# A change to a kernel

A Trainium2 kernel in raw Bass. Each change is traced through the code before it is run; then its result is given, and at the end why.

## The inputs

From the reference program:

~~~python
D_MODEL = 2048
BATCH = 1
SEQ = 256
DEPTH = 2
N_MIXERS = 2
N_HEADS = 16
HEAD_DIM = D_MODEL // N_HEADS
ATTN_WIDTH = N_HEADS * HEAD_DIM
MOBA_BLOCK = 256
MOBA_TOPK = 3
Q_CHUNK = 8
ROPE_THETA = 10000.0
CONV_WIDTH = D_MODEL
CONV_K = 31
RMS_EPS = 1e-6
LN_EPS = 1e-5
NEG = -1e30
N_ATTN_LAYERS = (DEPTH + 1) // 2
N_CONV_LAYERS = DEPTH // 2
kernel_name = "hybrid_moba_conformer_sandwich"
_drawn_inputs = setup_inputs
def setup_inputs(seed: int = 0) -> dict:
    key = jax.random.key(seed)
    ks = jax.random.split(key, 16)
    f32 = jnp.float32
    nrm = lambda k, shape, scale: jax.random.normal(k, shape, f32) * scale
    return {
        "x": nrm(ks[0], (BATCH, SEQ, D_MODEL), 1.0),
        "pre_norm_g": 1.0 + nrm(ks[1], (DEPTH, D_MODEL), 0.05),
        "post_norm_g": 1.0 + nrm(ks[2], (DEPTH, D_MODEL), 0.05),
        "attn_w_in": nrm(ks[3], (N_ATTN_LAYERS, D_MODEL, 4 * ATTN_WIDTH), D_MODEL ** -0.5),
        "attn_w_out": nrm(ks[4], (N_ATTN_LAYERS, ATTN_WIDTH, D_MODEL), ATTN_WIDTH ** -0.5),
        "conv_w_in": nrm(ks[5], (N_CONV_LAYERS, D_MODEL, 3 * CONV_WIDTH), D_MODEL ** -0.5),
        "conv_b_in": nrm(ks[6], (N_CONV_LAYERS, 2 * CONV_WIDTH), 0.02),
        "conv_w_dw": nrm(ks[7], (N_CONV_LAYERS, CONV_K, CONV_WIDTH), CONV_K ** -0.5),
        "conv_b_dw": nrm(ks[8], (N_CONV_LAYERS, CONV_WIDTH), 0.02),
        "conv_ln_g": 1.0 + nrm(ks[9], (N_CONV_LAYERS, CONV_WIDTH), 0.05),
        "conv_ln_b": nrm(ks[10], (N_CONV_LAYERS, CONV_WIDTH), 0.02),
        "conv_w_out": nrm(ks[11], (N_CONV_LAYERS, CONV_WIDTH, D_MODEL), CONV_WIDTH ** -0.5),
        "conv_b_out": nrm(ks[12], (N_CONV_LAYERS, D_MODEL), 0.02),
    }
def setup_inputs(seed=0):
    import zlib
    import numpy as np
    out = dict(_drawn_inputs(seed))
    spreads = {}
    factors = {'conv_b_in': 4.332, 'conv_ln_b': 4.847}
    for name, (base, spread) in spreads.items():
        noise = np.random.default_rng([zlib.crc32(name.encode()), seed]).standard_normal(out[name].shape)
        drawn = base * np.exp(spread * noise) if base else spread * noise
        out[name] = __import__('jax').numpy.asarray(drawn.astype(out[name].dtype))
    for name, factor in factors.items():
        out[name] = (out[name] * factor).astype(out[name].dtype)
    return out
~~~

## The kernel

This version passes the check below. Parts that the changes do not touch are left out, as marked.

~~~python
import numpy as np
from contextlib import ExitStack
import concourse.bass as bass
from concourse import mybir
P = 128
SEQ = 256
D = 2048
MT = SEQ // P
KT = D // P
NCOL = 512
SL_K = 2
SLICES = KT // SL_K
RING = 4
LOADS = 4
G = 4
NG = D // NCOL
# ... lines 17 to 20 left out
SCALE = float(P) ** -0.5
# ... lines 22 to 26 left out
S_Z = S_AG + 2 * NG * SLICES
S_OUT1 = S_Z + NG * SLICES
V_PRE0, V_PRE1, V_BA, V_BG, V_BDW, V_LNG, V_LNB = range(0, 7 * KT, KT)
NPRE = 2 * KT
NVEC = 5 * KT
ROOT_AT = 27
STAT_AT = 25
ROWS_AT = (7, 9, 11, 23)
LEAD = 2
SPLIT_AFTER = ((), (), (2,), (3,), (4, 5), (6,), (7, 8), (9,))
FINE = 2
# ... lines 38 to 44 stand in the diff
OUT1_ORDER = tuple([(n, k + i) for k in (0, 2, 4, 6) for n in (0, 1) for i in (0, 1)]
                   + [(n, i) for n in (2, 3) for i in range(SLICES)])
OUT1_LAST = (13, 15, 23, 31)
OUT1_POOL = 10
FINAL_AT = (0, 4, 8, 10)
SILU_AT = (1, 6)
OUT0_ORDER = tuple([(n, i) for n in (0, 1, 2) for i in range(6)] + [(n, i) for n in (0, 1, 2) for i in (6, 7)]
                   + [(3, i) for i in range(SLICES)])
OUT0_LAST = (19, 21, 23, 31)
# ... lines 54 to 57 left out
DW_ROWS = TAPS * KT // 4
def build(nc, x, pre_g, post_g, w_in0, w_out0, w_in1, b_in, w_dw, b_dw, ln_g, ln_b, w_out1, b_out,
# ... lines 60 to 63 left out
    with ctx:
        def sem(name):
            return ctx.enter_context(nc.semaphore(name))
        arena = ctx.enter_context(nc.sbuf_tensor("arena", [P, 207 * 256], f32))
        KB = 1024
# ... lines 69 to 77 left out
        raw = at("raw", 0, [P, LOADS, 4, NCOL])
        w_hi = at("w_hi", 32 * KB, [P, RING, SL_K, NCOL], f32r)
        w_lo = at("w_lo", 48 * KB, [P, RING, SL_K, NCOL], f32r)
        xrow = at("xrow", 64 * KB, [P, MT, D])
        A = 80 * KB
        xT_hi = at("xT_hi", A, [P, KT, SEQ], f32r)
        xT_lo = at("xT_lo", A + 16 * KB, [P, KT, SEQ], f32r)
        gpost0 = at("gpost0", A, [P, D])
        B = 112 * KB
        uT_hi = at("uT_hi", B, [P, KT, SEQ], f32r)
        uT_lo = at("uT_lo", B + 16 * KB, [P, KT, SEQ], f32r)
        c_row = at("c_row", B, [P, MT, D])
        brow = at("brow", B + 16 * KB, [P, 2 * D])
        z_row1 = at("z_row1", B + 16 * KB, [P, MT, D])
        y1 = at("y1", B, [P, MT, D])
        zT = at("zT", B, [P, KT - G, SEQ])
        gpost1 = at("gpost1", A + 16 * KB, [P, D])
        bout = at("bout", A + 24 * KB, [P, D])
        Dr = 144 * KB
        q_row = at("q_row", Dr, [P, MT, NCOL])
        k_row = at("k_row", Dr + 4 * KB, [P, MT, NCOL])
        rope_t = at("rope_t", Dr + 8 * KB, [P, MT, NCOL])
# ... lines 100 to 102 left out
        junk0 = at("junk0", Dr + 12 * KB, [P, NCOL])
        y0 = at("y0", Dr, [P, MT, D])
        ag_row = at("ag_row", Dr, [P, 2, MT, NCOL])
        sig = at("sig", Dr + 8 * KB, [P, 2, 2, SEQ])
        u_pad = at("u_pad", Dr + 12 * KB, [P, KT, UW])
        junk2 = at("junk2", B, [P, NCOL])
        yg1 = at("yg1", A, [P, MT, D])
        vT_hi = at("vT_hi", Dr, [P, KT, SEQ], f32r)
        vT_lo = at("vT_lo", Dr + 16 * KB, [P, KT, SEQ], f32r)
        C = 176 * KB
        v_row = at("v_row", C, [P, MT, NCOL])
        z_row = at("z_row", C + 4 * KB, [P, MT, NCOL])
        u_row = at("u_row", C + 8 * KB, [P, MT, NCOL])
        pT = at("pT", C + 12 * KB, [P, G, 3 * P])
        cT = at("cT", C, [P, KT, SEQ])
        uT = at("uT", C + 27 * KB, [P, G, SEQ])
        junk1 = at("junk1", C + 16 * KB, [P, NCOL])
# ... lines 120 to 136 left out
        rms = [small[:, 12 + 2 * i:14 + 2 * i] for i in range(4)]
# ... lines 138 to 146 left out
        acc = ctx.enter_context(nc.psum_tensor("acc", [P, 2, MT, NCOL], f32))
        X = [ctx.enter_context(nc.psum_tensor(f"X{i}", [P, NCOL], f32)) for i in range(4)]
# ... lines 149 to 151 left out
        w_used = [sem(f"w_used{i}") for i in range(RING)]
# ... lines 153 to 176 left out
        ssq_ready = sem("ssq_ready")
        ms_ready = sem("ms_ready")
        rms_ready = sem("rms_ready")
# ... lines 180 to 212 left out
        zT_done = sem("zT_done")
        z_turned = sem("z_turned")
        silu_ready = sem("silu_ready")
        t_ready = sem("t_ready")
        vhi_ready, vlo_ready = sem("vhi_ready"), sem("vlo_ready")
        y_ready = sem("y_ready")
        yg_ready = sem("yg_ready")
        o_ready = sem("o_ready")
# ... lines 221 to 226 stand in the diff
        def out0_bank(n, m):
            return X[2 + m][:] if n == 2 else acc[:, n % 2, m]
        block = ctx.enter_context(nc.Block())
        def cols(w):
            return w.rearrange("(t p) n -> p t n", p=P)
        def rounds(first, it, per, s):
            in_loop = first == S_AG and not isinstance(it, int)
            shift = RING if in_loop or first + s >= S_AG + RING else 0
            return it * (per // RING) + (first + s - shift) // RING + 1
        def apart(first, it, s):
            return first == S_AG and isinstance(it, int) and it == 0 and s < RING
        def hi_of(first, it, s):
            return w_first[s][0][:] if apart(first, it, s) else w_hi[:, s % RING]
        def lo_of(first, it, s):
            return w_first[s][1][:] if apart(first, it, s) else w_lo[:, s % RING]
# ... lines 242 to 245 left out
        def of_tile(t, even, pair, count):
            return (even, t // 2 + 1) if t % 2 == 0 else (pair, count)
        def loaded(first, it, per, s):
            n = it * (per // 2 // LOADS) + (first + s) // 2 // LOADS + 1
# ... lines 250 to 253 left out
        def _(sp):
            def load(first, it, per, j, w, col, k_group=None):
                u = first // 2 + j
                slot = u % LOADS
                if first or not isinstance(it, int) or it or j >= LOADS:
                    for i in (0, 1):
                        sp.wait_ge(lo_ready[(2 * u + i) % RING],
                                   rounds(first - 2 * LOADS, it, per, 2 * j + i))
                kg = j % 4 if k_group is None else k_group
                sp.dma_start(raw[:, slot], cols(w)[:, 4 * kg:4 * kg + 4, bass.ds(col, NCOL)]
                             ).then_inc(raw_ready[slot], 16)
            xv = x.rearrange("b (m p) n -> p (b m) n", p=P)
            wv = cols(w_in0[0])
            def x_load(first, last):
                c = slice(first * SEQ, (last + 1) * SEQ)
                sp.dma_start(xrow[:, :, c], xv[:, :, c]).then_inc(x_in[x_chunk(first)], 16)
            def w_load(n, first, last, done):
                k = 2 * SL_K * n
                sp.dma_start(raw[:, n, first:last + 1], wv[:, k + first:k + last + 1, 0:NCOL]).then_inc(done, 16)
            sp.dma_start(ident[:], identity).then_inc(ident_in, 16)
# ... lines 274 to 287 left out
            load(S_QKVZ, 0, 32, 4, w_in0[0], D)
            for v, rows, src in ((V_BA, 2 * KT, b_in), (V_BDW, KT, b_dw), (V_LNG, KT, ln_g), (V_LNB, KT, ln_b)):
                sp.dma_start(vec_rows[v - NPRE:v - NPRE + rows, :], src.rearrange("l (t c) -> (l t) c", c=P)
                             ).then_inc(vec_in, 16)
            sp.dma_start(cos_t[:], rope_cos).then_inc(rope_in, 16)
            sp.dma_start(sin_t[:], rope_sin).then_inc(rope_in, 16)
            sp.dma_start(mask[:], causal).then_inc(rope_in, 16)
            sp.dma_start(dw_rows[:], w_dw[0].rearrange("k (t c) -> (k t) c", c=P)
                         .rearrange("(q r) c -> r q c", r=DW_ROWS)).then_inc(dw_in, 16)
            for j in range(5, 16):
                load(S_QKVZ, 0, 32, j, w_in0[0], (j // 4) * D)
            with sp.Fori(1, NG) as g:
                for j in range(16):
                    load(S_QKVZ, g, 32, j, w_in0[0], g * NCOL + (j // 4) * D)
            for j in range(16):
                n, part = OUT0_ORDER[2 * j]
                load(S_OUT0, 0, 32, j, w_out0[0], n * NCOL, part // 2)
                if j == 3:
                    sp.wait_ge(w_used[RING - 1], rounds(S_OUT0, 0, 0, -1))
                    sp.dma_start(gpost0[:], post_g[0:1].to_broadcast([P, D])).then_inc(gpost0_in, 16)
            def pair_load(i, j):
                    u = S_AG // 2 + j
                    for r in (0, 1):
                        old = 2 * j + r - 2 * LOADS
                        if not isinstance(i, int):
                            sp.wait_ge(lo_ready[old % RING], rounds(S_AG, i, 16, old))
                        elif 0 <= old < RING:
                            sp.wait_ge(first_lo[old], 1)
                        else:
                            sp.wait_ge(lo_ready[old % RING], rounds(S_AG - 2 * LOADS, 0, 16, 2 * j + r))
                    kg = j % 4
                    for e in (0, 1):
                        sp.dma_start(raw[:, u % LOADS, :, e * SEQ:(e + 1) * SEQ],
                                     cols(w_in1[0])[:, 4 * kg:4 * kg + 4,
                                                    bass.ds(i * NCOL + (j // 4) * SEQ + e * D, SEQ)]
                                     ).then_inc(raw_ready[u % LOADS], 16)
            for j in range(8):
                pair_load(0, j)
                if j == 6:
                    sp.wait_ge(w_used[RING - 1], rounds(S_OUT0, 0, 0, 4 * SLICES - 1))
                    sp.dma_start(brow[:], b_in[0:1].to_broadcast([P, 2 * D])).then_inc(bias_in, 16)
            with sp.Fori(1, NG) as i:
                for j in range(8):
                    pair_load(i, j)
            with sp.Fori(0, NG) as n:
                for j in range(4):
                    load(S_Z, n, 8, j, w_in1[0], n * NCOL + 2 * D)
            for j in range(16):
                n, part = OUT1_ORDER[2 * j]
                load(S_OUT1, 0, 32, j, w_out1[0], n * NCOL, part // 2)
                if j == 5:
                    sp.wait_ge(w_used[RING - 1], rounds(S_OUT1, 0, 0, -1))
# ... lines 340 to 352 stand in the diff
                par = ((first + s) // SLICES) % 2
                a, rows = acc[:, par, m], slice(m * P, (m + 1) * P)
                wh, wl = hi_of(first, 0, s), lo_of(first, 0, s)
                for i in range(SL_K):
                    k = SL_K * (s % SLICES) + i
                    nc.tensor.matmul(a, hi[:, k, rows], wh[:, i], start=(k == 0), stop=False)
# ... lines 359 to 365 stand in the diff
                pe.wait_ge(lo_ready[slot], rounds(first, it, per, s))
                order = [(i, m) for i in range(SL_K) for m in range(MT)]
                for n, (i, m) in enumerate(order):
                    k = SL_K * part + i
                    rows = slice(m * P, (m + 1) * P)
                    a = banks[m][:] if banks else acc[:, par, m]
# ... lines 372 to 378 stand in the diff
                    for m in range(MT):
                        last = nc.tensor.transpose(bank[:, i * SEQ + m * P:i * SEQ + (m + 1) * P],
                                                   rows[:, m, (tile + i) * P:(tile + i + 1) * P], ident[:])
                return last
            def row_T(h, m):
                pe.wait_ge(x1_ready[m], h + 1)
                for i in range(2):
                    last = nc.tensor.transpose(X[h % 4][:, i * SEQ + m * P:i * SEQ + (m + 1) * P],
                                               xrow[:, m, (2 * h + i) * P:(2 * h + i + 1) * P], ident[:])
                last.then_inc(xT_done, 1)
            def acc_free(b):
# ... lines 390 to 394 left out
                if o >= 32:
                    pe.wait_ge(y_ready, MT * (o - 31))
            def input_T(layer, h):
# ... lines 398 to 407 left out
                if layer == 0 and h < FINE:
                    for t in (2 * h, 2 * h + 1):
                        for m in range(MT):
                            last = nc.tensor.transpose(X[t][:, m * P:(m + 1) * P], xrow[:, m, t * P:(t + 1) * P],
                                                       ident[:])
                        last.then_inc(xT_done if t % 2 else tile_T, 1)
                else:
                    pair_T(xrow, X[h % 4], 2 * h).then_inc(xT_done, 1)
            def staged_products(h):
                slot = h % RING
                n = h + 1
                passes = [(xT_hi, w_hi, ((xhi_ready, n), (hi_ready[slot], rounds(S_QKVZ, 0, 0, h)))),
                          (xT_lo, w_hi, ((xlo_ready, n),)),
                          (xT_hi, w_lo, ((lo_ready[slot], rounds(S_QKVZ, 0, 0, h)),))]
                for p, (xs, ws, needs) in enumerate(passes):
                    for which, count in needs:
                        pe.wait_ge(which, count)
                    for i in range(SL_K):
                        k = SL_K * h + i
                        for m in range(MT):
                            last = nc.tensor.matmul(acc[:, 0, m], xs[:, k, m * P:(m + 1) * P],
                                                    ws[:, slot, i], start=(k == 0 and p == 0), stop=False)
                last.then_inc(w_used[slot], 1)
            def tile_products(t):
                slot = t // 2
                n = t // 2 + 1
                passes = [(xT_hi, w_hi, (of_tile(t, tile_xhi, xhi_ready, n), of_tile(t, tile_whi, hi_ready[slot], 1))),
                          (xT_lo, w_hi, (of_tile(t, tile_xlo, xlo_ready, n),)),
                          (xT_hi, w_lo, (of_tile(t, tile_wlo, lo_ready[slot], 1),))]
                for p, (xs, ws, needs) in enumerate(passes):
                    for which, count in needs:
                        pe.wait_ge(which, count)
                    for m in range(MT):
                        last = nc.tensor.matmul(acc[:, 0, m], xs[:, t, m * P:(m + 1) * P], ws[:, slot, t % 2],
                                                start=(t == 0 and p == 0), stop=False)
                if t % 2:
                    last.then_inc(w_used[slot], 1)
# ... lines 445 to 468 left out
            nc.tensor.transpose(X[3][:, 0:NPRE], pre_rows[:], ident[0:NPRE, 0:NPRE]).then_inc(vec_T, 1)
# ... lines 470 to 516 left out
            for s in range(4 * SLICES):
                n, part = OUT0_ORDER[s]
# ... lines 519 to 522 left out
                if n == 0 and part % 2 == 0:
                    pe.wait_ge(ulo_ready, part // 2 + 1)
# ... lines 525 to 529 left out
            for s in last_slices:
                pe.wait_ge(lo_ready[s % RING], rounds(S_OUT0, 0, 0, s))
                last = row_products(S_OUT0, s, 0, uT_hi, uT_lo)
            last.then_inc(row0_done, 1)
            for s in last_slices:
# ... lines 535 to 538 left out
                row_products(S_OUT0, s, 1, uT_hi, uT_lo).then_inc(w_used[s % RING], 1)
# ... lines 540 to 562 left out
            for h in range(RING, SLICES):
                pe.wait_ge(xlo_ready, units(h, 1))
                slice_products(S_AG, 0, 16, h, xT_hi, xT_lo)
                if h + 2 < SLICES:
                    input_T(1, h + 2)
            def conv_input_pair(h, buf, first):
# ... lines 569 to 571 left out
                pair_T(ag_row[:, buf], X[0], 0).then_inc(agT_done, 1)
            def two_blocks(i, first):
                for s in range(SLICES if first else 0, 2 * SLICES):
# ... lines 575 to 579 left out
                    slice_products(S_AG, i, 16, s, xT_hi, xT_lo)
# ... lines 581 to 587 left out
            def conv_rows(j):
# ... lines 589 to 593 left out
                for m in range(MT):
                    for c in range(G):
                        last = nc.tensor.transpose(X[3 - 3 * m][:, c * P:(c + 1) * P],
                                                   cT[:, G * j + c, m * P:(m + 1) * P], ident[:])
                    last.then_inc(cR_done, 1)
            def statistics_wide():
                pe.wait_ge(rstd_ready, 1)
                for i, stat in enumerate((mv[:, :, 0], rstd)):
                    for m in range(MT):
                        last = nc.tensor.matmul(X[1][:, i * SEQ + m * P:i * SEQ + (m + 1) * P],
# ... lines 604 to 606 left out
            def last_gate_T():
                pe.wait_ge(rows_out, 28 + NG)
                for b in range(2):
                    last = pair_T(z_row1, X[2 + b], G * (NG - 1) + 2 * b)
                last.then_inc(zT_done, 1)
            for s in range(4 * SLICES):
                if s % SLICES == 0:
                    acc_free(28 + s // SLICES)
                slice_products(S_Z, 0, 0, s, xT_hi, xT_lo)
                if s == 3:
                    conv_input_pair(2 * NG - 1, 1, False)
                if s in ROWS_AT:
                    conv_rows(ROWS_AT.index(s))
                if s == STAT_AT:
                    statistics_wide()
            for s in range(4 * SLICES):
                n, part = OUT1_ORDER[s]
                if part == 0:
                    acc_free(32 + n)
# ... lines 626 to 632 stand in the diff
                for s in range(4 * SLICES - RING, 4 * SLICES):
                    slot = s % RING
                    pe.wait_ge(lo_ready[slot], rounds(S_OUT1, 0, 0, s))
                    for i in range(SL_K):
# ... lines 637 to 648 stand in the diff
            def high(first, it, per, s):
                u = first // 2 + s // 2
                slot = s % RING
                if isinstance(it, int) and first + it == 0 and s == 2:
                    act.wait_ge(half_in, 16)
                else:
                    act.wait_ge(raw_ready[u % LOADS], loaded(first, it, per, s))
                half = s % 2
                if apart(first, it, s):
                    nc.scalar.activation(w_first[s][0][:], raw[:, u % LOADS, 2 * half:2 * half + 2], ACT.Copy
                                         ).then_inc(first_hi[s], 1)
                    return
                if first or not isinstance(it, int) or it or s >= RING:
                    act.wait_ge(w_used[slot], rounds(first, it, per, s) - 1)
                nc.scalar.activation(w_hi[:, slot], raw[:, u % LOADS, 2 * half:2 * half + 2], ACT.Copy
                                     ).then_inc(hi_ready[slot], 1)
            def block_rows(first, it, per, s, dst, scale, func=ACT.Copy):
                act.wait_ge(w_used[RING - 1], rounds(first, it, per, s))
                par = ((first + s) // SLICES) % 2
                for m in range(MT):
                    last = nc.scalar.activation(dst[:, m], acc[:, par, m], func, scale=scale[:, m:m + 1])
                last.then_inc(rows_out, 1)
            def row_high(h, m):
# ... lines 672 to 674 left out
                for c in range(2):
                    t = 2 * h + c
                    last = nc.scalar.activation(
                        xT_hi[:, t, m * P:(m + 1) * P], X[h % 4][:, c * SEQ + m * P:c * SEQ + (m + 1) * P], ACT.Copy,
                        scale=vec[:, V_PRE1 + t:V_PRE1 + t + 1])
                last.then_inc(xhi_ready, 1)
            def input_high(layer, n, vcol):
                act.wait_ge(xT_done, units(n, 1) if layer else n + 1)
                for c in range(2):
                    t = 2 * n + c
                    last = nc.scalar.activation(
                        xT_hi[:, t], X[n % 4][:, c * SEQ:(c + 1) * SEQ], ACT.Copy,
                        scale=vec[:, vcol + t:vcol + t + 1])
                last.then_inc(xhi_ready, 1)
            def squares(junk, row, m, n, before):
                if before:
                    act.wait_ge(ssq_ready, before)
                nc.scalar.activation(junk, row, ACT.Square, accum_out=ssq[:, m, n:n + 1]).then_inc(ssq_ready, 1)
            act.dma_start(pre_rows[:], pre_g.rearrange("l (t c) -> (l t) c", c=P)).then_inc(pre_in, 16)
            act.wait_ge(vec_T, 1)
            nc.scalar.activation(vec[:, 0:NPRE], X[3][:, 0:NPRE], ACT.Copy).then_inc(vec_ready, 1)
            act.wait_ge(vec_ready, 1)
            def input_squares(junk, n, m, before):
                squares(junk, xrow[:, m, n * NCOL:(n + 1) * NCOL], m, n, before)
# ... lines 699 to 701 left out
            def tile_high(t):
                h, c = t // 2, t % 2
                if t:
                    ready, n = of_tile(t, tile_T, xT_done, h + 1)
                    act.wait_ge(ready, n)
                    nc.scalar.activation(xT_hi[:, t], X[t][:, 0:SEQ], ACT.Copy,
                                         scale=vec[:, V_PRE0 + t:V_PRE0 + t + 1]
# ... lines 709 to 713 left out
                nc.scalar.activation(w_hi[:, h, c], raw[:, 0, t], ACT.Copy
# ... lines 715 to 742 left out
            def exponentials(g, h, first):
# ... lines 744 to 746 left out
                for m in range(MT):
                    c = slice(0, P) if m == 0 else slice(P, 3 * P)
                    last = nc.scalar.activation(probs[:, h, c], X[h][:, c], ACT.Exp, bias=neg_max[:, h, m:m + 1],
                                                scale=SCALE, accum_out=row_sum[:, h, m:m + 1])
                last.then_inc(p_ready, 1)
            def group(g, first):
                for s in range(SLICES + LEAD if first else 0, 4 * SLICES):
# ... lines 754 to 756 left out
                    if s == 12 and first:
                        act.wait_ge(vec_T, 2)
                        nc.scalar.activation(vec[:, NPRE:NPRE + NVEC], X[1][:, 0:NVEC], ACT.Copy)
                        nc.scalar.activation(taps[:], X[0][:, 0:TAPS * KT], ACT.Copy).then_inc(vec_ready, 1)
                    if s == 11:
                        if first:
                            act.wait_ge(rms_ready, 1)
# ... lines 764 to 777 left out
            def out0_squares(n):
                for m in range(MT):
                    if n == NG - 1 and m == 0:
                        act.wait_ge(row0_done, 1)
                    else:
                        act.wait_ge(w_used[OUT0_LAST[n] % RING], rounds(S_OUT0, 0, 0, OUT0_LAST[n]))
# ... lines 784 to 831 left out
            def first_taps(e):
# ... lines 833 to 835 left out
                for c in range(2):
                    last = nc.scalar.activation(u_pad[:, 2 * e + c, PAD:UW], X[0][:, c * SEQ:(c + 1) * SEQ], ACT.Copy)
# ... lines 838 to 841 left out
                for c in range(2):
                    t = 2 * e + c
                    last = nc.scalar.activation(conv_bank(e)[:, c * SEQ:(c + 1) * SEQ], u_pad[:, t, 0:SEQ], ACT.Identity,
                                                scale=taps[:, t:t + 1], bias=vec[:, V_BDW + t:V_BDW + t + 1])
# ... lines 846 to 853 left out
            def affine_silu(n):
                act.wait_ge(norm_ready, n + 1)
                for t in range(4 * n, 4 * n + 4):
                    last = nc.scalar.activation(cT[:, t], cT[:, t], ACT.Silu, scale=vec[:, V_LNG + t:V_LNG + t + 1],
                                                bias=vec[:, V_LNB + t:V_LNB + t + 1])
                last.then_inc(silu_ready, 1)
            def final_high(n):
                act.wait_ge(t_ready, n + 1)
                nc.scalar.activation(vT_hi[:, 4 * n:4 * n + 4], cT[:, 4 * n:4 * n + 4], ACT.Copy).then_inc(vhi_ready, 1)
            for s in range(4 * SLICES):
# ... lines 864 to 868 left out
                if s % SLICES == 3 and s > SLICES:
                    n = s // SLICES - 1
                    block_rows(S_Z, 0, 0, 8 * n + 7, z_row1[:, :, n * NCOL:(n + 1) * NCOL], rms[2], ACT.Silu)
                for j in range(NG - 1):
                    for m in range(MT):
                        if s == ROWS_AT[j] + 3:
                            act.wait_ge(cR_done, MT * j + m + 1)
                            nc.scalar.activation(c_row[:, m, j * NCOL:(j + 1) * NCOL], X[3 - 3 * m][:], ACT.Copy
                                                 ).then_inc(c_ready, 1)
                if s in (30, 31):
# ... lines 879 to 886 stand in the diff
                    block_rows(S_Z, 0, 0, 31, z_row1[:, :, 3 * NCOL:4 * NCOL], rms[2], ACT.Silu)
                if s in FINAL_AT:
                    final_high(FINAL_AT.index(s))
                if s in SILU_AT:
# ... lines 891 to 897 stand in the diff
                u = first // 2 + s // 2
                slot = s % RING
                half = s % 2
                if apart(first, it, s):
                    dve.wait_ge(first_hi[s], 1)
                else:
                    dve.wait_ge(hi_ready[slot], rounds(first, it, per, s))
                nc.vector.tensor_tensor(lo_of(first, it, s), raw[:, u % LOADS, 2 * half:2 * half + 2],
                                        hi_of(first, it, s).bitcast(f32), ALU.subtract
                                        ).then_inc(first_lo[s] if apart(first, it, s) else lo_ready[slot], 1)
            def row_low(h, m):
                dve.wait_ge(xhi_ready, units(h, m))
                for c in range(2):
                    t, rows = 2 * h + c, slice(m * P, (m + 1) * P)
                    last = nc.vector.scalar_tensor_tensor(
                        out=xT_lo[:, t, rows], in0=X[h % 4][:, c * SEQ + m * P:c * SEQ + (m + 1) * P],
                        scalar=vec[:, V_PRE1 + t:V_PRE1 + t + 1], in1=xT_hi[:, t, rows].bitcast(f32),
                        op0=ALU.mult, op1=ALU.subtract)
                last.then_inc(xlo_ready, 1)
            def input_low(layer, n, vcol):
                dve.wait_ge(xhi_ready, units(n, 1) if layer else n + 1)
                for c in range(2):
                    t = 2 * n + c
                    last = nc.vector.scalar_tensor_tensor(
                        out=xT_lo[:, t], in0=X[n % 4][:, c * SEQ:(c + 1) * SEQ],
                        scalar=vec[:, vcol + t:vcol + t + 1], in1=xT_hi[:, t].bitcast(f32),
                        op0=ALU.mult, op1=ALU.subtract)
                last.then_inc(xlo_ready, 1)
            def mean_square(first):
                nc.vector.tensor_scalar(mean_sq, first, 1.0 / D, RMS_EPS, ALU.mult, ALU.add).then_inc(ms_ready, 1)
            def mean_of_parts(ready, count):
                dve.wait_ge(ssq_ready, ready)
                nc.vector.reduce_sum(mean_sum, ssq, AX.X).then_inc(sum_ready, 1)
                dve.wait_ge(sum_ready, count)
                mean_square(mean_sum)
            def tile_low(t):
                h, c = t // 2, t % 2
                if t == 0:
                    dve.wait_ge(vec_ready, 1)
                    dve.wait_ge(tile_T, 1)
                    nc.vector.tensor_scalar(xT_hi[:, 0], X[0][:, 0:SEQ], vec[:, V_PRE0:V_PRE0 + 1], None, ALU.mult
                                            ).then_inc(tile_xhi, 1)
                ready, n = of_tile(t, tile_xhi, xhi_ready, h + 1)
                dve.wait_ge(ready, n)
                nc.vector.scalar_tensor_tensor(
                    out=xT_lo[:, t], in0=X[t][:, 0:SEQ], scalar=vec[:, V_PRE0 + t:V_PRE0 + t + 1],
                    in1=xT_hi[:, t].bitcast(f32), op0=ALU.mult, op1=ALU.subtract
                    ).then_inc(xlo_ready if c else tile_xlo, 1)
                ready, n = of_tile(t, tile_whi, hi_ready[h], 1)
                dve.wait_ge(ready, n)
                nc.vector.tensor_tensor(w_lo[:, h, c], raw[:, 0, t], w_hi[:, h, c].bitcast(f32), ALU.subtract
# ... lines 949 to 959 left out
            def gate_outputs(g):
# ... lines 961 to 965 left out
                for m in range(MT):
                    for h in range(G):
                        c = slice(h * P, (h + 1) * P)
                        last = nc.vector.scalar_tensor_tensor(
                            out=u_row[:, m, c], in0=X[m][:, c], scalar=inv_sum[:, h, m:m + 1], in1=z_row[:, m, c],
# ... lines 971 to 979 left out
            def turn(dst, row, a, done):
# ... lines 981 to 986 left out
                last.then_inc(done, 1)
# ... lines 988 to 1015 left out
            def maxima(g, h):
                dve.wait_ge(s_done, G * g + h + 1)
                diagonal = X[h][:].rearrange("p (i t k) -> p i t k", i=2, t=2)[:, :, 0]
                nc.vector.tensor_tensor(diagonal, diagonal, mask[:].rearrange("p (i k) -> p i k", i=1)
                                        .to_broadcast([P, 2, P]), ALU.add).then_inc(masked, 1)
                dve.wait_ge(masked, G * g + h + 1)
                nc.vector.reduce_max(row_max[:, h, 0:1], X[h][:, 0:P], AX.X)
                nc.vector.reduce_max(row_max[:, h, 1:2], X[h][:, P:3 * P], AX.X).then_inc(max_ready, 1)
# ... lines 1024 to 1064 left out
            def mean_but_last(ready, count):
                dve.wait_ge(ssq_ready, ready)
                nc.vector.reduce_sum(mean_sum, ssq[:, :, 0:NG - 1], AX.X).then_inc(sum_ready, 1)
                dve.wait_ge(sum_ready, count)
                nc.vector.tensor_scalar(mean_part, mean_sum, 1.0 / D, RMS_EPS, ALU.mult, ALU.add
                                        ).then_inc(part_ready, 1)
            def mean_with_last(ready, part):
                dve.wait_ge(ssq_ready, ready)
                dve.wait_ge(part_ready, part)
                nc.vector.scalar_tensor_tensor(out=mean_sq, in0=ssq[:, :, NG - 1], scalar=1.0 / D, in1=mean_part,
                                               op0=ALU.mult, op1=ALU.add).then_inc(ms_ready, 1)
            mean_but_last(14, 2)
            def residual(c, r, y, done):
# ... lines 1078 to 1081 left out
                last.then_inc(done, 1)
# ... lines 1083 to 1088 left out
            def row_residual(m, hs):
                for h in hs:
                    c = slice(h * SEQ, (h + 1) * SEQ)
                    nc.vector.scalar_tensor_tensor(
                        out=xrow[:, m, c], in0=y0[:, m, c], scalar=rms[1][:, m:m + 1], in1=xrow[:, m, c],
                        op0=ALU.mult, op1=ALU.add).then_inc(x1_ready[m], 1)
            row_mean(0)
            out0_rows(NG - 1, (0,))
            dve.wait_ge(rms_ready, 2)
# ... lines 1098 to 1102 left out
            dve.wait_ge(rms_ready, 3)
# ... lines 1104 to 1123 left out
            def rows_biased(e):
                dve.wait_ge(w_used[RING - 1], rounds(S_AG, 0, 16, SLICES * e + SLICES - 1))
                if e == 0:
                    dve.wait_ge(rms_ready, 4)
# ... lines 1128 to 1137 left out
            def glu(e):
                dve.wait_ge(sig_ready, e + 1)
                a = ag_row[:, e % 2, :, 0:SEQ]
                nc.vector.tensor_tensor(a, a, sig[:, e % 2], ALU.mult).then_inc(glu_ready, 1)
            def conv_tap(h, c, k):
                part = conv_bank(h)[:, c * SEQ:(c + 1) * SEQ]
# ... lines 1144 to 1163 left out
            def row_stats(n):
                for m in range(MT):
                    if n == NG - 1:
                        dve.wait_ge(cR_done, MT * n + m + 1)
                        rows = X[3 - 3 * m][:]
                    else:
                        dve.wait_ge(c_ready, MT * n + m + 1)
                        rows = c_row[:, m, n * NCOL:(n + 1) * NCOL]
                    nc.vector.bn_stats(bn[:, m, n], rows).then_inc(bn_ready, 1)
            def turn_gate(n, steps):
                if steps[0] == 0:
                    dve.wait_ge(rows_out, 28 + n + 1)
                for a in steps:
                    turn(zT[:, G * n:G * (n + 1)], z_row1[:, :, n * NCOL:(n + 1) * NCOL], a, z_turned)
# ... lines 1178 to 1186 left out
            nc.vector.tensor_scalar(var_eps, mv[:, :, 1], LN_EPS, None, ALU.add).then_inc(var_ready, 1)
            def normalise(n):
                wide = [X[1][:, i * SEQ:(i + 1) * SEQ].rearrange("p (o r) -> p o r", o=1).to_broadcast([P, 4, SEQ])
# ... lines 1190 to 1194 left out
                nc.vector.tensor_tensor(c, c, wide[1], ALU.mult).then_inc(norm_ready, 1)
            def gate(n):
                dve.wait_ge(silu_ready, n + 1)
                if n < NG - 1:
                    dve.wait_ge(z_turned, 4 * (n + 1))
                    c = cT[:, 4 * n:4 * n + 4]
                    last = nc.vector.tensor_tensor(c, c, zT[:, 4 * n:4 * n + 4], ALU.mult)
                else:
                    dve.wait_ge(zT_done, 1)
                    for b in range(2):
                        c = cT[:, 4 * n + 2 * b:4 * n + 2 * b + 2]
                        last = nc.vector.tensor_tensor(c, c, X[2 + b][:].rearrange("p (t r) -> p t r", t=2), ALU.mult)
                last.then_inc(t_ready, 1)
            def final_low(n):
                dve.wait_ge(vhi_ready, n + 1)
                nc.vector.tensor_tensor(vT_lo[:, 4 * n:4 * n + 4], cT[:, 4 * n:4 * n + 4],
                                        vT_hi[:, 4 * n:4 * n + 4].bitcast(f32), ALU.subtract).then_inc(vlo_ready, 1)
# ... lines 1212 to 1219 left out
            turn_gate(1, (2, 3))
            gate(1)
            normalise(3)
            final_low(1)
            turn_gate(2, range(4))
            gate(2)
            gate(3)
            final_low(2)
# ... lines 1228 to 1237 stand in the diff
                    dve.wait_ge(bcast1_in, 32)
                c = slice(n * NCOL, (n + 1) * NCOL)
                nc.vector.tensor_tensor(y1[:, m, c], acc[:, n % 2, m], bout[:, c], ALU.add).then_inc(y_ready, 1)
            def out1_gained(n, m):
                dve.wait_ge(y_ready, MT * n + m + 1)
                c = slice(n * NCOL, (n + 1) * NCOL)
                nc.vector.tensor_tensor(yg1[:, m, c], y1[:, m, c], gpost1[:, c], ALU.mult).then_inc(yg_ready, 1)
            for s in range(OUT1_POOL, 4 * SLICES):
                low(S_OUT1, 0, 0, s)
                if s in (17, 19, 27):
                    n = (17, 19, 27).index(s)
                    for m in range(MT):
# ... lines 1250 to 1255 stand in the diff
            def last_residual(m, c):
                nc.vector.scalar_tensor_tensor(
                    out=xrow[:, m, c], in0=yg1[:, m, c], scalar=rms[3][:, m:m + 1], in1=xrow[:, m, c],
                    op0=ALU.mult, op1=ALU.add).then_inc(o_ready, 1)
            def last_mean(ready, m):
                dve.wait_ge(ssq_ready, ready)
                dve.wait_ge(part_ready, 2)
                nc.vector.scalar_tensor_tensor(out=mean_sq[:, m:m + 1], in0=ssq[:, m, NG - 1:NG], scalar=1.0 / D,
                                               in1=mean_part[:, m:m + 1], op0=ALU.mult, op1=ALU.add
                                               ).then_inc(ms_ready, 1)
            last_mean(31, 0)
            dve.wait_ge(rms_ready, 5)
# ... lines 1268 to 1280 stand in the diff
            nc.gpsimd.memset(m_half, -0.5).then_inc(const_set, 1)
            pool.wait_ge(const_set, 2)
            def inverse_root(out_, in_, power, ready, count, done):
                pool.wait_ge(ready, count)
                nc.gpsimd.tensor_tensor(out_, in_, power, ALU.pow).then_inc(done, 1)
            inverse_root(rms[0], mean_sq, m_half, ms_ready, 1, rms_ready)
            pool.wait_ge(rope_in, 48)
            def rotate(row, block_no, steps):
                pool.wait_ge(rows_out, block_no)
                for m in range(MT):
                    v = row[:, m].rearrange("p (h d) -> p h d", h=G)
                    t = rope_t[:, m].rearrange("p (h d) -> p h d", h=G)
                    for a in range(2):
                        o = slice(a * HALF, (a + 1) * HALF)
                        w = slice((1 - a) * HALF, (2 - a) * HALF)
                        last = nc.gpsimd.tensor_tensor(
                            t[:, :, o], v[:, :, w], sin_t[:, m:m + 1, o].to_broadcast([P, G, HALF]), ALU.mult)
                last.then_inc(rope_step, 1)
                pool.wait_ge(rope_step, steps + 1)
                for m in range(MT):
                    v = row[:, m].rearrange("p (h d) -> p h d", h=G)
                    last = nc.gpsimd.tensor_tensor(v, v, cos_t[:, m:m + 1, :].to_broadcast([P, G, P]), ALU.mult)
                last.then_inc(rope_step, 1)
                pool.wait_ge(rope_step, steps + 2)
                last = nc.gpsimd.tensor_tensor(row[:], row[:], rope_t[:], ALU.add)
# ... lines 1306 to 1310 left out
            def low(first, it, per, s):
                u = first // 2 + s // 2
                slot = s % RING
                half = s % 2
                pool.wait_ge(hi_ready[slot], rounds(first, it, per, s))
                nc.gpsimd.tensor_tensor(w_lo[:, slot], raw[:, u % LOADS, 2 * half:2 * half + 2],
                                        w_hi[:, slot].bitcast(f32), ALU.subtract).then_inc(lo_ready[slot], 1)
            for m in range(MT):
                inverse_root(rms[1][:, m:m + 1], mean_sq[:, m:m + 1], m_half[:, m:m + 1], ms_ready, 2 + m, rms_ready)
            for s in range(RING, 10):
                low(S_AG, 0, 16, s)
            inverse_root(rms[2], mean_sq, m_half, ms_ready, 4, rms_ready)
            for s in range(10, 2 * SLICES):
                low(S_AG, 0, 16, s)
            with pool.Fori(1, NG) as j:
                for s in range(2 * SLICES):
                    low(S_AG, j, 16, s)
            for s in range(4 * SLICES):
                if s == ROOT_AT:
                    inverse_root(rstd, var_eps, m_half, var_ready, 1, rstd_ready)
                low(S_Z, 0, 0, s)
            for s in range(OUT1_POOL):
# ... lines 1333 to 1338 stand in the diff
    import concourse.bacc as bacc
    from concourse.bass_utils import run_bass_kernel_spmd
    inv_freq = (1.0 / (_ROPE_THETA ** (np.arange(HALF, dtype=np.float32) * 2.0 / P))).astype(np.float32)
    ang = np.arange(SEQ, dtype=np.float32)[:, None] * inv_freq[None, :]
    cos, sin = np.cos(ang), np.sin(ang)
    by_row = lambda a: np.ascontiguousarray(a.reshape(MT, P, P).transpose(1, 0, 2), np.float32)
    ins = dict(
        x=x, pre_g=pre_norm_g, post_g=post_norm_g, w_in0=attn_w_in, w_out0=attn_w_out, w_in1=conv_w_in,
        b_in=conv_b_in, w_dw=conv_w_dw, b_dw=conv_b_dw, ln_g=conv_ln_g, ln_b=conv_ln_b, w_out1=conv_w_out,
# ... lines 1348 to 1356 left out
    args["out"] = nc.dram_tensor("out", (1, SEQ, D), mybir.dt.float32, kind="ExternalOutput").ap()
# ... lines 1358 to 1360 left out
~~~

## The check

Each version is built for the chip and then run in the instruction-level simulator with its race detector on. The run must end, and the outputs must be finite and agree with the reference within bounds. A version can fail by a data race, a semaphore race, a deadlock, NaN or inf, wrong values, a read of memory that it has not written, or a refusal by the build. The simulator fills memory that was never written with NaN and refuses most reads of bytes that still belong to an earlier tile.

## Change 1, to the kernel above

~~~diff
--- before.py
+++ after.py
@@ -38,7 +38,8 @@
 SQUARES_AFTER = (1, 2, 3, 5)
 STAGED = 4
 OUT_PARTS = ([slice(c, c + NCOL) for c in range(0, D, NCOL)],
-             [slice(0, 768), slice(768, 1408), slice(1408, 1792), slice(1792, D)])
+             [slice(512, 1024), slice(1024, 1536), slice(1536, 1856), slice(1856, D)])
+POOL_PARTS = [slice(0, 256), slice(256, 512)]
 BLK = 32
 BIASED_AT = {(0, 20): 1, (1, 14): 2, (2, 9): 3, (3, 5): 4, (4, 2): 5, (4, 26): 6, (5, 22): 7}
 GLU_AT = {(0, 25): 1, (1, 19): 2, (2, 14): 3, (3, 10): 4, (4, 7): 5, (5, 1): 6, (5, 27): 7}
@@ -221,6 +222,10 @@
         row0_done = sem("row0_done")
         part_ready = sem("part_ready")
         row1_done = sem("row1_done")
+        biased_ready = sem("biased_ready")
+        x1_copied = sem("x1_copied")
+        scaled = sem("scaled")
+        pool_out = sem("pool_out")
         stored = sem("stored")
         def conv_bank(e):
             return X[1 + e % 2]
@@ -340,13 +345,19 @@
                     sp.dma_start(gpost1[:], post_g[1:2].to_broadcast([P, D])).then_inc(bcast1_in, 16)
                     sp.dma_start(bout[:], b_out[0:1].to_broadcast([P, D])).then_inc(bcast1_in, 16)
             ov = out.rearrange("b (m p) n -> p (b m) n", p=P)
-            n = 0
-            for m in range(MT):
-                for c in OUT_PARTS[m]:
-                    n += 1
-                    sp.wait_ge(o_ready, n)
-                    sp.dma_start(ov[:, m, c], xrow[:, m, c]).then_inc(stored, 16)
-            sp.wait_ge(stored, 16 * n)
+            def store(m, c, ready, count):
+                sp.wait_ge(ready, count)
+                sp.dma_start(ov[:, m, c], xrow[:, m, c]).then_inc(stored, 16)
+            for i, c in enumerate(OUT_PARTS[0]):
+                store(0, c, o_ready, i + 1)
+            done = len(OUT_PARTS[0])
+            store(1, OUT_PARTS[1][0], o_ready, done + 1)
+            store(1, POOL_PARTS[0], pool_out, 1)
+            store(1, OUT_PARTS[1][1], o_ready, done + 2)
+            store(1, POOL_PARTS[1], pool_out, 2)
+            store(1, OUT_PARTS[1][2], o_ready, done + 3)
+            store(1, OUT_PARTS[1][3], o_ready, done + 4)
+            sp.wait_ge(stored, 16 * (done + len(OUT_PARTS[1]) + len(POOL_PARTS)))
         @block.tensor
         def _(pe):
             def row_products(first, s, m, hi, lo):
@@ -359,7 +370,7 @@
                     nc.tensor.matmul(a, hi[:, k, rows], wl[:, i], start=False, stop=False)
                     last = nc.tensor.matmul(a, lo[:, k, rows], wh[:, i], start=False, stop=(k == KT - 1))
                 return last
-            def slice_products(first, it, per, s, hi, lo, place=None, banks=None):
+            def slice_products(first, it, per, s, hi, lo, place=None, banks=None, pause=None):
                 slot = s % RING
                 block_no, part = place or (s // SLICES, s % SLICES)
                 par = (first // SLICES + block_no) % 2
@@ -372,7 +383,7 @@
                     nc.tensor.matmul(a, hi[:, k, rows], w_hi[:, slot, i], start=(k == 0), stop=False)
                     nc.tensor.matmul(a, hi[:, k, rows], w_lo[:, slot, i], start=False, stop=False)
                     last = nc.tensor.matmul(a, lo[:, k, rows], w_hi[:, slot, i], start=False,
-                                            stop=(k == KT - 1))
+                                            stop=(k == KT - 1 or n == pause))
                 last.then_inc(w_used[slot], 1)
             def pair_T(rows, bank, tile):
                 for i in range(2):
@@ -626,7 +637,8 @@
                 if n == 0 and part % 2 == 0:
                     pe.wait_ge(vlo_ready, part // 2 + 1)
                 if s < 4 * SLICES - RING:
-                    slice_products(S_OUT1, 0, 0, s, vT_hi, vT_lo, (n, part))
+                    slice_products(S_OUT1, 0, 0, s, vT_hi, vT_lo, (n, part),
+                                   pause=SL_K * MT - 1 if s == 4 * SLICES - RING - 1 else None)
                 if s == 1:
                     last_gate_T()
             def last_products(m):
@@ -637,12 +649,14 @@
                         k = SL_K * (s % SLICES) + i
                         rows = slice(m * P, (m + 1) * P)
                         a = acc[:, 1, m]
-                        nc.tensor.matmul(a, vT_hi[:, k, rows], w_hi[:, slot, i], start=False, stop=False)
-                        nc.tensor.matmul(a, vT_hi[:, k, rows], w_lo[:, slot, i], start=False, stop=False)
+                        nc.tensor.matmul(a, vT_hi[:, k, rows], w_hi[:, slot, i], start=False, stop=False, skip_group_check=m == 1)
+                        nc.tensor.matmul(a, vT_hi[:, k, rows], w_lo[:, slot, i], start=False, stop=False, skip_group_check=m == 1)
                         last = nc.tensor.matmul(a, vT_lo[:, k, rows], w_hi[:, slot, i], start=False,
-                                                stop=(k == KT - 1))
+                                                stop=(k == KT - 1),
+                                                skip_group_check=m == 1)
                 return last
             last_products(0).then_inc(row0_done, 1)
+            pe.wait_ge(biased_ready, 1)
             last_products(1).then_inc(row1_done, 1)
         @block.scalar
         def _(act):
@@ -879,8 +893,21 @@
                     affine_silu(s - 30)
             def out1_squares(n):
                 for m in range(MT):
-                    act.wait_ge(y_ready, MT * n + m + 1)
-                    squares(junk1[:], y1[:, m, n * NCOL:(n + 1) * NCOL], m, n, 24 + MT * n + m)
+                    if n == NG - 1 and m == 1:
+                        act.wait_ge(row1_done, 1)
+                        y = acc[:, 1, 1]
+                    else:
+                        act.wait_ge(y_ready, MT * n + m + 1)
+                        y = y1[:, m, n * NCOL:(n + 1) * NCOL]
+                    squares(junk1[:], y, m, n, 24 + MT * n + m)
+            def x1_to_banks():
+                for n in range(1, NG):
+                    nc.scalar.activation(X[n][:], xrow[:, 1, n * NCOL:(n + 1) * NCOL], ACT.Copy).then_inc(x1_copied, 1)
+            def scaled_parts():
+                act.wait_ge(rms_ready, 6)
+                act.wait_ge(yg_ready, MT * (NG - 1))
+                for c in POOL_PARTS:
+                    nc.scalar.activation(yg1[:, 1, c], yg1[:, 1, c], ACT.Copy, scale=rms[3][:, 1:2]).then_inc(scaled, 1)
             for s in range(4 * SLICES):
                 high(S_OUT1, 0, 0, s)
                 if s == 3:
@@ -891,7 +918,9 @@
                     affine_silu(2 + SILU_AT.index(s))
                 if s in (18, 20, 28):
                     out1_squares((18, 20, 28).index(s))
+            x1_to_banks()
             out1_squares(NG - 1)
+            scaled_parts()
         @block.vector
         def _(dve):
             def low(first, it, per, s):
@@ -1228,10 +1257,7 @@
             final_low(3)
             def out1_biased(n, m):
                 if n == NG - 1:
-                    if m == 0:
-                        dve.wait_ge(row0_done, 2)
-                    else:
-                        dve.wait_ge(row1_done, 1)
+                    dve.wait_ge(row0_done, 2)
                 else:
                     dve.wait_ge(w_used[OUT1_LAST[n] % RING], rounds(S_OUT1, 0, 0, OUT1_LAST[n]))
                 if n == 0:
@@ -1250,6 +1276,12 @@
                         out1_biased(n, m)
                     for m in range(MT):
                         out1_gained(n, m)
+            def bias_in_bank():
+                s = 4 * SLICES - RING - 1
+                dve.wait_ge(w_used[s % RING], rounds(S_OUT1, 0, 0, s))
+                a = acc[:, 1, 1]
+                nc.vector.tensor_tensor(a, a, bout[:, (NG - 1) * NCOL:D], ALU.add).then_inc(biased_ready, 1)
+            bias_in_bank()
             mean_but_last(30, 4)
             out1_biased(NG - 1, 0)
             out1_gained(NG - 1, 0)
@@ -1268,13 +1300,17 @@
             dve.wait_ge(yg_ready, MT * (NG - 1) + 1)
             for c in OUT_PARTS[0]:
                 last_residual(0, c)
-            out1_biased(NG - 1, 1)
-            out1_gained(NG - 1, 1)
             last_mean(32, 1)
+            nc.vector.tensor_tensor(yg1[:, 1, (NG - 1) * NCOL:D], acc[:, 1, 1], gpost1[:, (NG - 1) * NCOL:D], ALU.mult
+                                    ).then_inc(yg_ready, 1)
             dve.wait_ge(rms_ready, 6)
             dve.wait_ge(yg_ready, MT * NG)
             for c in OUT_PARTS[1]:
-                last_residual(1, c)
+                n = c.start // NCOL
+                dve.wait_ge(x1_copied, n)
+                nc.vector.scalar_tensor_tensor(
+                    out=xrow[:, 1, c], in0=yg1[:, 1, c], scalar=rms[3][:, 1:2], in1=X[n][:, c.start - n * NCOL:c.stop - n * NCOL],
+                    op0=ALU.mult, op1=ALU.add).then_inc(o_ready, 1)
         @block.gpsimd
         def _(pool):
             nc.gpsimd.memset(idle[:], 0.0).then_inc(const_set, 1)
@@ -1333,6 +1369,9 @@
                 low(S_OUT1, 0, 0, s)
             for m in range(MT):
                 inverse_root(rms[3][:, m:m + 1], mean_sq[:, m:m + 1], m_half[:, m:m + 1], ms_ready, 5 + m, rms_ready)
+            for i, c in enumerate(POOL_PARTS):
+                pool.wait_ge(scaled, i + 1)
+                nc.gpsimd.tensor_tensor(xrow[:, 1, c], yg1[:, 1, c], xrow[:, 1, c], ALU.add).then_inc(pool_out, 1)
 _ROPE_THETA = 10000.0
 def kernel(x, pre_norm_g, post_norm_g, attn_w_in, attn_w_out, conv_w_in, conv_b_in, conv_w_dw, conv_b_dw,
            conv_ln_g, conv_ln_b, conv_w_out, conv_b_out):
~~~

### Trace

1. The diff in order.
- Constants: `OUT_PARTS[1]` becomes 512-1024, 1024-1536, 1536-1856, 1856-2048; `POOL_PARTS` is 0-256 and 256-512.
- Four new semaphores: `biased_ready`, `x1_copied`, `scaled`, `pool_out`.
- SP: stores rewritten around `store`, with counts on `o_ready` and `pool_out`.
- PE: `pause` adds a stop in `slice_products`; `last_products` gets `skip_group_check` for m=1; a wait on `biased_ready` precedes the second call.
- ACT: squares for n=3, m=1 read `acc[:, 1, 1]`; `x1_to_banks` writes X[1..3]; `scaled_parts` scales `yg1` in place.
- DVE: `bias_in_bank` adds `bout` into `acc[:, 1, 1]`; row 1's bias and gain calls go, and one product from the bank replaces them; the residual reads X[n].
- Pool: two adds into `xrow[:, 1, 0:512]`.

2. Stop flag. `pause=SL_K * MT - 1` is 3, at s = 32-4-1 = 27. `OUT1_ORDER[27]` is (3, 3). In `enumerate(order)`, n = 0..3 gives (0,0), (0,1), (1,0), (1,1), so n=3 is i=1, m=1, and the third matmul there carries stop. Its bank must be the one `last_products` continues, `acc[:, 1, 1]`; n=3 has odd parity, as `last_products` and `acc[:, n % 2, m]` agree. Only m=1 closes; m=0 stays open and is continued by `last_products(0)` with the check on. With `pause=None` the comparison is False for other slices.

3. Does the accumulation survive the DVE write? The Trainium skill's PSUM page says VectorE writes neither set nor clear the written bits, and that a matmul without `first_mm` adds where the bit is set. The start at k=0 and later matmuls covered all 512 columns and 128 partitions, so every bit is set. Slices 28..31 use `start=False` with the group check skipped, so they add onto partial sum plus bias. k runs 8..15, and k=15 carries stop. The value is product plus bias, with the bias added once.

4. Order around `bias_in_bank`. DVE waits on `w_used[3]` at the round of s=27, which the last matmul of that slice increments. The skill's TensorE page states that matmuls complete in program order, so earlier writes to the bank are done. PE then runs `last_products(0)` on `acc[:, 1, 0]`, a different 2 KiB bank, and `pe.wait_ge(biased_ready, 1)` holds m=1. `bout` arrived before DVE's own earlier `bcast1_in` wait of 32 at n=0. The operands are one PSUM and one SBUF input with an fp32 PSUM output, which is legal.

5. Can that wait close a cycle? DVE reaches `bias_in_bank` after `low` for s=31, which needs ACT's `high(31)`, which needs `w_used[3]` from s=27. None of these needs `last_products`. `mean_but_last(30, 4)` comes after the bias and needs the n=2 squares, issued by ACT at s=28, from y values DVE writes at s=27. There is no cycle.

6. Counts with a producer removed. `y_ready` now ends at 7, not 8. Waits on it: ACT for n=3, m=0 asks for 7; DVE `out1_gained(3, 0)` asks for 7; the m=1 branch waits on `row1_done` instead. PE's `acc_free` serves blocks up to n=3, and its middle lines are left out; reuse for n=3 only needs n=1's values, which are untouched. `row0_done` reaches 2 through attention and `last_products(0)`; the removed branch was only for m=1.

7. Row 1 squares. n=3, m=0 waits `ssq_ready` 30 and raises it to 31. m=1 waits `row1_done` 1, then 31, reads the bank and raises it to 32. `junk1` is rewritten only after the preceding square finished. DVE's product reads the same bank: is that a two-reader collision? `last_mean(32, 1)` precedes it on DVE and waits `ssq_ready` 32, so ACT's read has finished. That wait also carries PE's completion to DVE.

8. `yg_ready`: n=0..2 give 6, row 0 of n=3 gives 7, the bank product gives 8 = `MT * NG`. Row 0 waits for 7 and row 1 for 8, both met. ACT's wait for 6 covers `yg1[:, 1, 0:512]`.

9. X banks as storage. `x1_to_banks` comes after ACT's s loop. X[2] and X[3] were last filled by `last_gate_T` and read by `gate(3)`, which raises `t_ready` to 4; ACT's `final_high(3)` at s=10 waits for that. X[1] held the wide statistics, last read by `normalise(3)`; `affine_silu(3)` at s=6 waits for `norm_ready` 4. The printed PE lines afterwards write only acc. All three banks are free, and ACT writes fp32 to them.

10. Source and overwrite of `xrow[:, 1]`. ACT copies columns 512-2047 before DVE overwrites them: c.start//512 gives 1, 2, 3, 3, with waits for `x1_copied` 1, 2, 3, 3. Slices are X[1] and X[2] full, X[3] 0:320, X[3] 320:512. The residual has one PSUM tensor input and an SBUF scalar. The x1 values ACT reads were ready long before, since convolution input and squares descend from them. Row 0 residuals touch other bytes.

11. Scaling and Pool. ACT waits `rms_ready` 6: the increments are 1, then two, then one, then two, and the last is rms[3] column 1. That root needs `ms_ready` 6 from `last_mean(32, 1)`, which needs ACT's squares, already issued ahead of `scaled_parts`. Pool waits `scaled` 1 and 2, then adds SBUF to SBUF on 256 columns. DVE's parts start at 512, so no overlap in `yg1` or `xrow`.

12. Stores. Four row 0 stores use `o_ready` 1..4; row 1 uses 5, then `pool_out` 1, then 6, `pool_out` 2, then 7 and 8. DVE produces exactly 8 and Pool 2. Row 1 columns 0-256-512-1024-1536-1856-2048 are covered once. The final wait is 16*(4+4+2) = 160 for ten DMAs. Each producer semaphore has one engine as its source.

13. Weighing. No fault follows from the printed lines. The riskiest access is the DVE read and write of `acc[:, 1, 1]` in mid-accumulation; the stop at s=27, the `w_used[3]` wait and `pe.wait_ge(biased_ready, 1)` close it. The remaining doubt is how the check treats the resumed group, which `skip_group_check` addresses. The forecast is that the check passes.

Verdict before the run: it passes the check (chance of passing: 88 in 100).

### Result

The version passed the check. It also gave the right result on a Trainium2 chip.

## Why change 1 passed

A near version failed with a data race:

~~~text
PsumBankConflict: PSUM bank conflict (core 0): Activation READ(acc) and the earlier DVE READ(acc) both use PSUM bank 3, partitions 0-31, and nothing orders them: the earlier instruction is DVE instruction #1229 and engine Activation is only synchronized with DVE instructions through #1222.
Prior Instruction I-6447 : DVE TensorTensor wait:S[row1_done]>=1 out=[dt.float32@yg1_77_set+3584:[[4096, 128], [1, 512]]] in=[dt.float32@acc_set+1536:[[2048, 128], [1, 512]], dt.float32@gpost1_63_set+1536:[[2048, 128], [1, 512]]] op=AluOpType.mult  update:S[yg_ready]++1
[cut]
~~~

From that version to this one:

~~~diff
--- before.py
+++ after.py
@@ -1301,8 +1301,7 @@
             for c in OUT_PARTS[0]:
                 last_residual(0, c)
-            dve.wait_ge(row1_done, 1)
+            last_mean(32, 1)
             nc.vector.tensor_tensor(yg1[:, 1, (NG - 1) * NCOL:D], acc[:, 1, 1], gpost1[:, (NG - 1) * NCOL:D], ALU.mult
                                     ).then_inc(yg_ready, 1)
-            last_mean(32, 1)
             dve.wait_ge(rms_ready, 6)
             dve.wait_ge(yg_ready, MT * NG)
~~~

The easiest place to break is bank 3, `acc[:, 1, 1]`, which ACT squares and DVE multiplies by `gpost1`. Both are reads, yet the rule, from the message and from the Trainium skill's PSUM page, is that two engines on one bank and quadrant must be ordered, reads against reads included.

The ACT square starts after `act.wait_ge(row1_done, 1)` and, as `squares` number 32, increments `ssq_ready`. In the passing version `last_mean(32, 1)` stands before the DVE product and waits for `ssq_ready` 32. The square has then finished, and with it the matmuls behind `row1_done`.

The near version put `dve.wait_ge(row1_done, 1)` before the product and called `last_mean(32, 1)` after it. Both readers were released by the same PE increment. The message names this pair: a DVE `TensorTensor` waiting for `row1_done`, reading `acc_set+1536` and `gpost1`, against an Activation read of acc in bank 3. Only the position of `last_mean` and the wait differ.

VectorE's write into the bank, in `bias_in_bank`, is held by `w_used` of slice 27 before it and `pe.wait_ge(biased_ready, 1)` after it. The written bits stay set through a VectorE write, as the PSUM page states, so slices 28 to 31 add to the biased sum.

The trace in hindsight. The forecast was right. Step 7 decided it: it asked about a collision of two readers and closed it with "`last_mean(32, 1)` precedes it on DVE and waits `ssq_ready` 32", which is the ordering the near version lacked. The recount gives slice 27 as (3, 3), `y_ready` ending at 7, `yg_ready` 8, `rms_ready` 6 and 160 for ten stores. Step 6 leaned partly on the left-out lines of `acc_free`, and said so. The pass settles the doubt in step 13 that the check might refuse the resumed group; the right result on the chip supports the biased sum of step 3. The near version on a chip: not run.

To carry over. When a change lets a second engine read a PSUM bank directly, check that one reader waits for the other's completion increment; a shared wait on the PE producer does not order the two reads.
